# A change to a kernel

A Trainium2 kernel in raw Bass. Each change is traced through the code before it is run; then its result is given, and at the end why.

## The inputs

From the reference program:

~~~python
D_MODEL = 1024
BATCH = 1
SEQ = 1024
DEPTH = 2
DEC_BATCH = 8
DEC_SEQ = 8
PAST_LEN = 2048
PAGE_SIZE = 128
F32 = jnp.float32
N_EVEN = (DEPTH + 1) // 2
N_ODD = DEPTH // 2
GLA_HEADS = 4
GLA_DK = 64
GLA_DV = 128
GLA_GATE_RANK = 16
GLA_TAU = 16.0
GLA_CHUNK = 16
DSA_HEADS = 8
DSA_KV_HEADS = 2
DSA_GROUP = DSA_HEADS // DSA_KV_HEADS
HEAD_DIM = 64
IDX_HEADS = 8
IDX_DIM = 64
DSA_TOPK = 256
DSA_QBLOCK = 128
SWA_HEADS = 16
SWA_KV_HEADS = 4
SWA_GROUP = SWA_HEADS // SWA_KV_HEADS
WINDOW = 128
ROPE_THETA = 150000.0
D_FF = -(-8 * D_MODEL // (3 * 256)) * 256
ALPHA = (2.0 * DEPTH) ** 0.25
BETA = (8.0 * DEPTH) ** -0.25
LN_EPS = 1e-5
RMS_EPS = 1e-6
EVEN_COLS = (GLA_HEADS * GLA_DK, GLA_HEADS * GLA_DK, GLA_HEADS * GLA_DV, GLA_HEADS * GLA_DV, GLA_GATE_RANK,
             DSA_HEADS * HEAD_DIM, DSA_KV_HEADS * HEAD_DIM, DSA_KV_HEADS * HEAD_DIM,
             IDX_HEADS * IDX_DIM, IDX_DIM, IDX_HEADS)
EVEN_MIX = GLA_HEADS * GLA_DV + DSA_HEADS * HEAD_DIM
def setup_inputs(seed: int = 0) -> dict:
    key = jax.random.key(seed)
    ks = iter(jax.random.split(key, 32))
    nrm = lambda shape, scale: jax.random.normal(next(ks), shape, F32) * scale
    n_pages = PAST_LEN // PAGE_SIZE
    n_used = DEC_BATCH * n_pages
    n_pool = n_used + (n_used + 3) // 4
    perm = jax.random.permutation(next(ks), n_pool)
    page_table = perm[:n_used].reshape(DEC_BATCH, n_pages).astype(jnp.int32)
    return {
        "x_prompt": nrm((BATCH, SEQ, D_MODEL), 1.0),
        "x_sample": nrm((DEC_BATCH, DEC_SEQ, D_MODEL), 1.0),
        "cache_k": nrm((N_EVEN, n_pool, PAGE_SIZE, DSA_KV_HEADS, HEAD_DIM), 1.0),
        "cache_v": nrm((N_EVEN, n_pool, PAGE_SIZE, DSA_KV_HEADS, HEAD_DIM), 1.0),
        "cache_idx": nrm((N_EVEN, n_pool, PAGE_SIZE, IDX_DIM), 1.0),
        "state_gla": nrm((N_EVEN, DEC_BATCH, GLA_HEADS, GLA_DK, GLA_DV), 1.0),
        "state_swa_k": nrm((N_ODD, DEC_BATCH, WINDOW, SWA_KV_HEADS, HEAD_DIM), 1.0),
        "state_swa_v": nrm((N_ODD, DEC_BATCH, WINDOW, SWA_KV_HEADS, HEAD_DIM), 1.0),
        "page_table": page_table,
        "w_in_even": nrm((N_EVEN, D_MODEL, sum(EVEN_COLS)), D_MODEL ** -0.5),
        "gla_gate_w2": nrm((N_EVEN, GLA_GATE_RANK, GLA_HEADS * GLA_DK), GLA_GATE_RANK ** -0.5),
        "gla_gate_b": nrm((N_EVEN, GLA_HEADS * GLA_DK), 0.1),
        "gla_norm_g": 1.0 + nrm((N_EVEN, GLA_DV), 0.02),
        "w_out_even": nrm((N_EVEN, EVEN_MIX, D_MODEL), EVEN_MIX ** -0.5 * BETA),
        "w_in_odd": nrm((N_ODD, D_MODEL, sum(ODD_COLS)), D_MODEL ** -0.5),
        "swa_sinks": nrm((N_ODD, SWA_HEADS), 1.0),
        "w_out_odd": nrm((N_ODD, ODD_MIX, D_MODEL), ODD_MIX ** -0.5 * BETA),
        "ffn_w_gu": nrm((DEPTH, D_MODEL, 2 * D_FF), D_MODEL ** -0.5),
        "ffn_w_down": nrm((DEPTH, D_FF, D_MODEL), D_FF ** -0.5 * BETA),
        "ln_g": 1.0 + nrm((DEPTH, 2, D_MODEL), 0.02),
        "ln_b": nrm((DEPTH, 2, D_MODEL), 0.02),
    }
def setup_inputs(seed=0):
    import zlib
    import numpy as np
    out = dict(_drawn_inputs(seed))
    spreads = {}
    factors = {'gla_norm_g': 31.054,
     'swa_sinks': 8.0,
     'cache_k': 4.07,
     'cache_v': 3.288,
     'cache_idx': 3.466}
    for name, (base, spread) in spreads.items():
        noise = np.random.default_rng([zlib.crc32(name.encode()), seed]).standard_normal(out[name].shape)
        drawn = base * np.exp(spread * noise) if base else spread * noise
        out[name] = __import__('jax').numpy.asarray(drawn.astype(out[name].dtype))
    for name, factor in factors.items():
        out[name] = (out[name] * factor).astype(out[name].dtype)
    return out
~~~

## The kernel

This version passes the check below. Parts that the changes do not touch are left out, as marked.

~~~python
from contextlib import ExitStack
import math
import concourse.bass as bass
from concourse import mybir
ALU = mybir.AluOpType
ACT = mybir.ActivationFunctionType
AX_X = mybir.AxisListType.X
F32 = mybir.dt.float32
F32R = mybir.dt.float32r
BF16 = mybir.dt.bfloat16
I32 = mybir.dt.int32
U8 = mybir.dt.uint8
P = 128
D = 1024
# ... lines 15 to 17 left out
NT = SEQ // P
NTOK = SEQ + NS
TILES = NT + 1
# ... lines 21 to 26 left out
C_GQ, C_GK, C_GV, C_GR, C_GG, C_IK, C_IW, C_DK, C_DV, C_DQ, C_IQ, C_END = (
# ... lines 28 to 40 left out
BLOCK = [0, 1] + list(range(NT - 1, 1, -1))
AHEAD = 2
# ... lines 43 to 75 left out
def even_in(nc, st, A, C, O, x_tile, H, Hs):
    dq = halved([by_group(W_DQ)])
    PROJ = [(C_IQ, [(0, W_IQ, NP)]), (C_IQ + NP, [(0, W_IQ + NP, NP)]),
# ... lines 79 to 106 left out
    with ExitStack() as ctx:
# ... lines 108 to 121 left out
        t_done = sem("x_transposed")
# ... lines 123 to 145 left out
        def store_stage(sp, c, b):
            q, c0 = stage_no(c, b) % 4, PROJ[c][0] - C_GR
            rows2 = slice(2 * b * P, (2 * b + 2) * P)
            sp.dma_start(st.h_dram[rows2, c0:c0 + NP].rearrange("(t p) c -> p t c", p=P), stage[:, q, :, :]).then_inc(st_out[q], 16)
# ... lines 150 to 171 left out
        def projection_units(pe, c0, c1, done):
            for c in range(c0, c1):
                for k in range(KD):
                    pe.wait_ge(w_split, KD * c + k + 1)
                    for u in range(NB):
                        if k == 0 and c > c0:
                            pe.wait_ge(done, NB * (c - 1 - c0) + u + 1)
# ... lines 179 to 185 left out
        def evict(act, c, u, done):
# ... lines 187 to 191 left out
            c0, n = PROJ[c][0], width[c]
# ... lines 193 to 217 left out
        with ExitStack() as early, nc.Block() as block:
            isb = lambda n, s, d=F32: early.enter_context(nc.sbuf_tensor(f"idx_{n}", s, d))
# ... lines 220 to 232 left out
            num, num1, thr, more, ones = isb("num", [P, 1]), isb("num1", [P, 1]), isb("thr", [P, 1]), isb("more", [P, 1]), isb("ones", [P, 1])
# ... lines 234 to 240 left out
            dt_done, dt_relu, sum_done = isem("dots"), isem("relu"), isem("summed")
# ... lines 242 to 253 left out
            def _(sp):
                sp.dma_start(pages[:, :], A["page_table"].rearrange("(o a) b -> o (a b)", o=1)).then_inc(pin, 16)
                for i in range(TILES):
                    if i >= 2:
                        sp.wait_ge(t_done, 2 * (i - 1))
# ... lines 259 to 269 left out
                for c in range(1, CW + 1):
                    load_w(sp, c)
                    if c == 1:
                        load_index(sp, 1, 0, PAGES)
                        sp.wait_ge(t_done, 2 * TILES)
# ... lines 275 to 299 left out
            def _(pool):
                pool.wait_ge(pin, 16)
                load_index(pool, 0, 0, PAGES, 1)
                pool.wait_ge(t_done, 2 * TILES)
# ... lines 304 to 312 left out
            def _(pe):
                I64 = st.ident[0:NS, 0:NS]
                for i in range(TILES):
                    r = rows(i)
                    pe.wait_ge(x_in[i % 2], 16 * (i // 2 + 1))
                    for h in range(2):
# ... lines 319 to 325 left out
                        last.then_inc(t_done, 1)
# ... lines 327 to 352 left out
                def dots(m):
                    pe.wait_ge(it_copied, m + 1)
                    nc.tensor.matmul(work, query_of(m // NQ), ikT[:, m % 2, :], start=True, stop=True).then_inc(dt_done, 1)
# ... lines 356 to 387 left out
            def _(act):
                for j in range(2 * TILES):
                    act.wait_ge(t_done, j + 1)
# ... lines 391 to 495 left out
        t_done, t_act, gg_act = gsem("qk_transposed"), gsem("qk_copied"), gsem("gg_copied")
# ... lines 497 to 503 left out
        sq_done, ms_done, rs_done, y_done = gsem("sq_done"), gsem("ms_done"), gsem("rs_done"), gsem("y_done")
# ... lines 505 to 514 left out
        with nc.Block() as block:
            @block.sync
            def _(sp):
# ... lines 518 to 540 left out
                for i in range(NT):
                    sp.wait_ge(y_done, i + 1)
# ... lines 543 to 555 left out
            def _(pe):
# ... lines 557 to 560 left out
                def gate_inputs(i):
                    r = rows(i)
                    nc.tensor.transpose(misc[0:16, 256:256 + r], tile_of(i)[0:r, C_GG:C_GG + 16], st.ident[0:r, 0:r]).then_inc(gg_done, 1)
# ... lines 564 to 570 left out
                def qk_transposes(i):
                    r, T = rows(i), tile_of(i)
# ... lines 573 to 577 left out
                    last.then_inc(t_done, 1)
# ... lines 579 to 601 left out
                def outputs(i):
                    r, T = rows(i), tile_of(i)
# ... lines 604 to 616 left out
                def state_products(i, bank, kin_of):
                    T = tile_of(i)
# ... lines 619 to 670 left out
            def _(act):
# ... lines 672 to 685 left out
                def qk_copies(i):
                    r = rows(i)
                    act.wait_ge(t_done, i + 1)
# ... lines 689 to 694 left out
                def decays(i):
# ... lines 696 to 699 left out
                    if i < NT:
                        nc.scalar.activation(E, E, ACT.Exp, scale=1 / TAU).then_inc(e_done, 1)
                    else:
                        nc.scalar.activation(E[:, 0:4, :, 0:r], E[:, 0:4, :, 0:r], ACT.Exp, scale=1 / TAU)
                        nc.scalar.activation(E[:, NL, :, 0:r], E[:, NL, :, 0:r], ACT.Exp, scale=1 / TAU).then_inc(e_done, 1)
                def output_squares(i):
                    r = rows(i)
                    act.wait_ge(o_done, i + 1)
                    if i >= 1:
                        act.wait_ge(y_done, i)
# ... lines 710 to 721 left out
                def inverse_rms(i):
# ... lines 723 to 725 left out
                    nc.scalar.activation(rs[0:r, :], rs[0:r, :], ACT.Exp, scale=-0.5).then_inc(rs_done, 1)
# ... lines 727 to 783 left out
            def _(dve):
# ... lines 785 to 861 left out
                def gated_output(i):
                    r, T = rows(i), tile_of(i)
# ... lines 864 to 869 left out
                    ins.then_inc(y_done, 1)
# ... lines 871 to 877 left out
                for i in range(NT):
                    n = lv(i + 1)
                    for l in range(NL):
# ... lines 881 to 885 left out
                        elif l == 3:
# ... lines 887 to 889 left out
                        elif l == 4:
                            sums(i + 1)
                            differences(i + 1, 1, min(4, n))
                        elif l == 5 and n > 4:
# ... lines 894 to 909 left out
                dve.wait_ge(y_done, TILES)
def dsa_out(nc, st, A, C, O, YTs, hT, bias_ahead):
    HEADS = [(kv, g) for g in range(4) for kv in range(2)]
    HOLD_EVERY = 2
    NH, NO, RING_T, RING_X = len(HEADS), TILES, 4, 4
    W0, KI0 = C_GR, C_IK
    S0, RING_Q, RING_B = 2 + AHEAD, 3, 2 + AHEAD
    T_GR, T_DQ, T_END = 0, 512, 1024
    chunks = lambda t: -(-(t + 1) * P // 512)
    ptg = lambda s: -(-(BLOCK[s] + 1) // 4)
    out_tile = [NT] + BLOCK
    def passes(s):
# ... lines 922 to 937 stand in the diff
            return range(s * n // 2, (s + 1) * n // 2)
        return range(n) if searched(s) < NT else range(0)
# ... lines 940 to 948 stand in the diff
            if i >= 0:
                dots_before[(i, n)] = len(dot_no)
            for u in part:
                if u[0] == "dots":
                    d = len(dot_no)
                    dot_bank[u] = d % 4 if i < 0 else 2 * HEADS[n][0] + d % 2
                    dot_no[u] = d
                else:
                    pass_no[u] = len(pass_no)
    ahead = len([u for u in passes(-1) if u[0] != "dots"])
    dots_ahead = len([u for u in passes(-1) if u[0] == "dots"])
    for c in range(2):
        pass_no[("out", NT, c)] = len(pass_no)
    XN = 3
    slots = []
# ... lines 964 to 972 stand in the diff
        sb = lambda n, s, d=F32: ctx.enter_context(nc.sbuf_tensor(f"dsa_{n}", s, d))
        sem = lambda n: st.sem(f"dsa_{n}")
        HT, KI = sb("H", [P, RING_T, T_END]), sb("KI", [P, NT, C_DQ - KI0])
        KT, IKT = sb("KT", [P, SEQ]), sb("IKT", [P, SEQ])
        qT, iqT = sb("qT", [P, 2, 4, P]), sb("iqT", [P, 4, P])
        rel = sb("rel", [P, 4, 512])
# ... lines 979 to 982 left out
        IQ = sb("IQ", [P, RING_Q, 512])
        identb = sb("identb", [P, P], BF16)
        causal = sb("causal", [P, P])
        Pb, PT = sb("P", [P, 2, SEQ]), sb("PT", [P, 2, NT, P])
        mx, nm, sm, rs = sb("mx", [P, 2]), sb("nm", [P, 2]), sb("sm", [P, 2, NH]), sb("rs", [P, NH])
        wbuf, gb = sb("wo", [P, 2, KD, 512]), sb("gb", [P, 2, D])
        X, YT = sb("X", [P, RING_X, D]), sb("YT", [P, 2, KD, P])
# ... lines 990 to 996 left out
        p7_done, p7_read = sem("pass_done"), sem("pass_read")
        dot_done, dot_read, dots_added = sem("dots_done"), sem("dots_read"), sem("dots_added")
        b_done, weighted, search_begun, dot_scaled = sem("bias_ready"), sem("head_weights"), sem("search_begun"), sem("dots_scaled")
        s_done, m_done, e_done = sem("scores"), sem("max_done"), sem("probs")
        t_done, t_read = sem("slot_done"), sem("slot_read")
        o_done, y_done = sem("o_done"), sem("y_done")
# ... lines 1003 to 1006 left out
        def tile(s):
            return HT[:, s % RING_T, :]
# ... lines 1009 to 1012 left out
        def bank(name):
            return ps[:, 4 + number[name] % 2, :]
# ... lines 1015 to 1018 left out
        with nc.Block() as block:
            @block.sync
            def _(sp):
                sp.dma_start(causal[:, :], C["causal"]).then_inc(cin, 16)
                def load_h(s):
                    rows_of = slice(BLOCK[s] * P, (BLOCK[s] + 1) * P)
                    sp.dma_start(tile(s)[:, T_GR:T_DQ], st.h_dram[rows_of, C_GR - W0:C_GG - W0]).then_inc(h_in[s % RING_T], 16)
                    sp.dma_start(tile(s)[:, T_DQ:T_END], st.h_dram[rows_of, C_DQ - W0:C_IQ - W0]).then_inc(h_in[s % RING_T], 16)
# ... lines 1027 to 1049 left out
                for j in range(NO):
# ... lines 1051 to 1053 left out
                    if j + RING_T < NT:
                        sp.wait_ge(t_done, number[("y", j, 1)] + 1)
                        load_h(j + RING_T)
                    if S0 + RING_Q + j < NT:
                        sp.wait_ge(p7_done, pass_no[("iq", S0 + j)] + 1)
                        load_iq(S0 + RING_Q + j)
                    if j + RING_X < NO:
                        sp.wait_ge(saved, 16 * (j + 1))
                        sp.wait_ge(t_done, number[("x", j, 1)] + 1)
# ... lines 1063 to 1065 left out
            def _(pe):
                def slot_free(name):
                    n = number[name]
                    if n >= 2:
                        pe.wait_ge(t_read, n - 1)
                def bank7(u):
# ... lines 1072 to 1076 left out
                    if u[0] == "iq" or u[0] == "q":
                        if u[0] == "iq":
                            T = IQ[:, u[1] % RING_Q, :]
                            pe.wait_ge(iq_in[u[1] % RING_Q], 16 * ((u[1] - S0) // RING_Q + 1))
                        else:
                            T = tile(u[1])[:, T_DQ:T_DQ + 512]
                            wait_tile(pe, u[1])
                        for g in range(4):
                            last = nc.tensor.transpose(b7[:, g * P:(g + 1) * P], T[:, g * P:(g + 1) * P], st.ident[:, :])
                    elif u[0] == "out":
# ... lines 1087 to 1091 left out
                        elif c == 0:
                            pe.wait_ge(t_read, number[("y", j - 1, 1)] + 1)
                        for k in range(KD):
                            y = YTs[:, k, 0:r] if t == NT else YT[:, (j - 1) % 2, k, :]
                            last = nc.tensor.matmul(b7[0:r, :], y, wbuf[:, c, k, :], start=(k == 0), stop=(k == KD - 1))
                    else:
                        f, c0 = u[1], kcol(C_IK if u[0] == "index_keys" else C_DK)
                        pe.wait_ge(ki_in, 32)
                        for t in range(4):
                            last = nc.tensor.transpose(b7[:, t * P:(t + 1) * P], KI[:, 4 * f + t, c0:c0 + P], st.ident[:, :])
                    last.then_inc(p7_done, 1)
                def dots(u):
                    _, t, h, c = u
                    d, n = dot_no[u], min(512, (t + 1) * P - 512 * c)
                    nc.tensor.matmul(ps[:, dot_bank[u], 0:n], iqT[half(h % 2), h // 2, :],
                                     IKT[half(h % 2), 512 * c:512 * c + n], start=True, stop=True).then_inc(dot_done, 1)
                def scores(i, n):
                    kv, g = HEADS[n]
                    a = i * NH + n
                    if n == 0:
                        pe.wait_ge(b_done, i + 1 if i < 2 else max(2, i + 1 - AHEAD))
# ... lines 1113 to 1122 stand in the diff
                                         start=True, stop=False)
                        last = nc.tensor.matmul(ps[:, 2 * kv + c, 0:w], qT[half(kv), i % 2, g, :],
                                                KT[half(kv), 512 * c:512 * c + w], start=False, stop=True)
                    last.then_inc(s_done, 1)
                def transpose_probs(i, n):
                    a = i * NH + n
                    pe.wait_ge(e_done, a + 1)
                    for c in range(ptg(i)):
                        slot_free(("p", i, n, c))
                        for j in range(4 * c, min(4 * c + 4, BLOCK[i] + 1)):
                            last = nc.tensor.transpose(bank(("p", i, n, c))[:, (j % 4) * P:(j % 4 + 1) * P],
                                                       Pb[:, a % 2, j * P:(j + 1) * P], st.ident[:, :])
                        last.then_inc(t_done, 1)
                def values(i, n):
                    kv, g = HEADS[n]
                    a, h = i * NH + n, kv * 4 + g
                    pe.wait_ge(t_read, number[("p", i, n, ptg(i) - 1)] + 1)
                    if n == 0 and i >= 1:
                        pe.wait_ge(y_done, i)
                    v0 = kcol(C_DV) + kv * HD
                    for j in range(BLOCK[i] + 1):
                        last = nc.tensor.matmul(ps[:, 6, h * HD:(h + 1) * HD], PT[:, a % 2, j, :], KI[:, j, v0:v0 + HD],
                                                start=(j == 0), stop=(j == BLOCK[i]))
                    last.then_inc(o_done, 1)
                def x_transposes(j):
                    r = rows(out_tile[j])
                    pe.wait_ge(norm_done, j + 1)
                    for hf in range(2):
                        slot_free(("x", j, hf))
                        for k in range(4):
                            kk = 4 * hf + k
                            last = nc.tensor.transpose(bank(("x", j, hf))[:, k * P:k * P + r],
                                                       X[0:r, j % RING_X, kk * P:(kk + 1) * P], st.ident[0:r, 0:r])
                        last.then_inc(t_done, 1)
                def hold_clock(u, i):
                    w = min(512, (BLOCK[i] + 1) * P)
                    for _ in range(6 * 512 // w):
                        nc.tensor.matmul(ps[:, dot_bank[u], 0:w], identb[:, :], bias_of(i)[:, 0:w], start=True, stop=True)
                for u in passes(-1):
                    if u[0] == "dots":
                        if dot_no[u] >= 4:
                            pe.wait_ge(dot_read, dot_no[u] - 3)
                        if dot_no[u] == 0:
                            pe.wait_ge(p7_read, pass_no[("iq", S0)] + 1)
# ... lines 1167 to 1178 stand in the diff
                        for u in share[n][0]:
                            if u[0] == "dots":
                                if u[2:] == (0, 0):
                                    pe.wait_ge(p7_read, pass_no[("iq", BLOCK.index(u[1]))] + 1)
                                pe.wait_ge(dot_read, dot_no[u] - 1)
                                if dot_no[u] % HOLD_EVERY == 0:
                                    hold_clock(u, i)
                                dots(u)
# ... lines 1187 to 1199 stand in the diff
                x_transposes(NT)
            @block.scalar
            def _(act):
                def bank7(u):
                    if u[0] == "out":
                        return
                    if u[0] == "dots":
# ... lines 1207 to 1210 left out
                        nc.scalar.activation(rel[:, d % 4, 0:n], ps[:, dot_bank[u], 0:n], ACT.Relu).then_inc(dot_read, 1)
                        if u[2:] == (0, 0):
                            act.wait_ge(weighted, BLOCK.index(u[1]) - S0 + 1)
                        act.wait_ge(dot_read, d + 1)
                        nc.scalar.activation(rel[:, d % 4, 0:n], rel[:, d % 4, 0:n], ACT.Copy,
                                             scale=iws[:, u[2]:u[2] + 1]).then_inc(dot_scaled, 1)
                        return
                    act.wait_ge(p7_done, pass_no[u] + 1)
                    b7, full = pass_bank(u), pass_bank(u).rearrange("p (a t) -> p a t", a=4)
                    if u[0] == "iq":
                        nc.scalar.copy(iqT[:, :, :], full).then_inc(p7_read, 1)
                    elif u[0] == "index_keys":
                        nc.scalar.copy(IKT[:, 512 * u[1]:512 * (u[1] + 1)], b7).then_inc(p7_read, 1)
                    elif u[0] == "keys":
# ... lines 1225 to 1227 left out
                def exps(i, n):
                    kv, g = HEADS[n]
                    a, L = i * NH + n, (BLOCK[i] + 1) * P
                    act.wait_ge(m_done, a + 1)
                    if a >= 2:
                        j, m = (a - 2) // NH, (a - 2) % NH
                        act.wait_ge(t_done, number[("p", j, m, ptg(j) - 1)] + 1)
                    nc.scalar.activation(Pb[:, a % 2, 0:L], ps[:, 2 * kv:2 * kv + 2, :].rearrange("p b n -> p (b n)")[:, 0:L],
                                         ACT.Exp, bias=nm[:, a % 2:a % 2 + 1], scale=AS,
                                         accum_out=sm[:, i % 2, n:n + 1]).then_inc(e_done, 1)
                def copy_probs(i, n):
                    a = i * NH + n
                    if a >= 2:
                        act.wait_ge(o_done, a - 1)
                    for c in range(ptg(i)):
                        w = min(4, BLOCK[i] + 1 - 4 * c)
                        act.wait_ge(t_done, number[("p", i, n, c)] + 1)
                        nc.scalar.copy(PT[:, a % 2, 4 * c:4 * c + w, :],
                                       bank(("p", i, n, c))[:, 0:w * P].rearrange("p (a t) -> p a t", t=P)).then_inc(t_read, 1)
                def copy_x(j):
                    t = out_tile[j]
                    for hf in range(2):
                        act.wait_ge(t_done, number[("x", j, hf)] + 1)
                        nc.scalar.copy(hT[:, 4 * hf:4 * hf + 4, t * P:t * P + rows(t)],
                                       bank(("x", j, hf)).rearrange("p (k t) -> p k t", k=4)[:, :, 0:rows(t)]).then_inc(t_read, 1)
                def deviation(j):
                    r = rows(out_tile[j])
                    act.wait_ge(var_ready, j + 1)
                    nc.scalar.activation(rstd[0:r, j, :], mv[0:r, j, 1:2], ACT.Sqrt).then_inc(std_ready, 1)
                def scale(j):
                    r = rows(out_tile[j])
                    act.wait_ge(gained, j + 1)
# ... lines 1260 to 1284 stand in the diff
                copy_x(NT)
                act.wait_ge(t_read, len(slots))
            @block.gpsimd
            def _(pool):
                def add_dots(u):
                    _, t, h, c = u
# ... lines 1291 to 1300 left out
                    if h == 0:
                        if d > 0 and c == 0:
                            pool.wait_ge(search_begun, BLOCK.index(t) - S0)
# ... lines 1304 to 1311 left out
                for u in passes(-1):
                    if u[0] == "dots":
                        add_dots(u)
                pool.wait_ge(gain_in, 32)
                for i in range(NT):
                    if i >= 1:
                        shift(i - 1)
                    for n in range(NH):
                        for u in shares(i)[n][0]:
# ... lines 1321 to 1325 left out
            def _(dve):
# ... lines 1327 to 1332 left out
                def residual(u):
# ... lines 1334 to 1337 left out
                    dve.wait_ge(p7_done, pass_no[u] + 1)
# ... lines 1339 to 1341 left out
                def center(j):
                    r, x = rows(out_tile[j]), X[0:rows(out_tile[j]), j % RING_X, :]
                    dve.wait_ge(p7_read, pass_no[("out", j, 1)] + 1)
# ... lines 1345 to 1355 left out
                def top_round(s, k):
                    t = BLOCK[s]
                    L = (t + 1) * P
                    if k == 0:
                        dve.wait_ge(dots_added, dot_no[("dots", t, 7, chunks(t) - 1)] + 1)
# ... lines 1361 to 1368 left out
                def row_max(i, n):
                    kv, g = HEADS[n]
                    a, L = i * NH + n, (BLOCK[i] + 1) * P
                    dve.wait_ge(s_done, a + 1)
                    link(nc.vector.reduce_max(mx[:, a % 2:a % 2 + 1],
                                              ps[:, 2 * kv:2 * kv + 2, :].rearrange("p b n -> p (b n)")[:, 0:L], AX_X))
                    if a >= 2:
# ... lines 1376 to 1390 stand in the diff
                            if u[0] == "out":
                                residual(u)
                                if u[2] == 1:
                                    center(i)
                    dve.wait_ge(e_done, (i + 1) * NH)
                    link(nc.vector.reciprocal(rs[:, :], sm[:, i % 2, :]))
                    dve.wait_ge(o_done, (i + 1) * NH)
                    for kv in range(2):
                        ins = nc.vector.tensor_tensor(
                            T[:, T_DQ + kv * 256:T_DQ + (kv + 1) * 256].rearrange("p (g d) -> p g d", g=4),
                            ps[:, 6, kv * 256:(kv + 1) * 256].rearrange("p (g d) -> p g d", g=4),
                            rs[:, kv::2].unsqueeze(2).to_broadcast([P, 4, HD]), ALU.mult)
                    ins.then_inc(y_done, 1)
# ... lines 1404 to 1408 left out
def dsa_sample(nc, st, A, C, O, Hs, XT, bias_ahead):
    W0, W_KI, ROUNDS = C_GR, 2 * HD + 8, TOPK // 8
    dots = [(a, h, c) for a in range(AHEAD) for h in range(8) for c in range(-(-(BLOCK[2 + a] + 1) * P // 512))]
    EARLY = 10
    NB, NP_ = DEC_BATCH, DEC_BATCH // 2
    scr_y = nc.dram_tensor("scratch_y", (NS, 512), F32, kind="Internal").ap()
    n_pool = A["cache_k"].shape[1]
    with ExitStack() as ctx:
# ... lines 1417 to 1419 left out
        KI, IQ = sb("KI", [P, NT, W_KI]), sb("IQ", [P, AHEAD, 512])
# ... lines 1421 to 1429 left out
        Pb, PT = sb("P", [P, LK]), sb("PT", [P, PAGES + 1, P])
# ... lines 1431 to 1441 left out
        dot_done, dot_read, dot_added = sem("dots"), sem("dots_read"), sem("dots_added")
        spread = sem("spread_ready")
        kt_done, kt_act, kn_copied = sem("k_transposed"), sem("k_copied"), sem("k_new_copied")
        s_done, m_done, e_done, pt_done, pt_copied = (sem("scores"), sem("max"), sem("probs"), sem("p_transposed"),
                                                      sem("p_copied"))
        o_done, y_done, y_out, y_in, yt_done, yt_copied = (sem("o"), sem("y"), sem("y_out"), sem("y_in"),
# ... lines 1448 to 1459 left out
        with nc.Block() as block:
            @block.sync
            def _(sp):
# ... lines 1463 to 1480 left out
                sp.wait_ge(y_done, NP_ - 2)
# ... lines 1482 to 1484 left out
            def _(pool):
# ... lines 1486 to 1488 left out
                for p in range(NP_):
                    pool.wait_ge(y_done, p + 1)
# ... lines 1491 to 1499 left out
            def _(pe):
# ... lines 1501 to 1516 left out
                for d, (a, h, c) in enumerate(dots):
                    if d >= 4:
                        pe.wait_ge(dot_read, d - 3)
# ... lines 1520 to 1522 left out
                pe.wait_ge(dot_read, len(dots))
# ... lines 1524 to 1538 left out
                for p in range(NP_):
# ... lines 1540 to 1570 left out
                    if p >= 1:
                        pe.wait_ge(y_done, p)
# ... lines 1573 to 1584 left out
                for k in range(KD):
                    c0 = C_GR + k * P if k < 4 else C_DQ + (k - 4) * P
# ... lines 1587 to 1589 left out
            def _(act):
# ... lines 1591 to 1604 left out
                for d, (a, h, c) in enumerate(dots):
# ... lines 1606 to 1609 left out
                    nc.scalar.activation(rel[:, d % 4, 0:n], ps[:, 3 + d % 4, 0:n], ACT.Relu).then_inc(dot_read, 1)
# ... lines 1611 to 1642 left out
            def _(dve):
# ... lines 1644 to 1652 left out
                def add_dot(d):
# ... lines 1654 to 1656 left out
                    dve.wait_ge(dot_read, d + 1)
# ... lines 1658 to 1663 left out
                def search_round(a, k):
                    L = (BLOCK[2 + a] + 1) * P
                    if k == 0:
                        dve.wait_ge(dot_added, dots.index((a, 7, -(-L // 512) - 1)) + 1)
# ... lines 1668 to 1676 left out
                rounds = [(a, k) for a in range(AHEAD) for k in range(ROUNDS)]
                later, per = list(range(first, len(dots))), -(-(len(rounds) - EARLY) // NP_)
# ... lines 1679 to 1684 left out
                for p in range(NP_):
# ... lines 1686 to 1700 left out
                    ins.then_inc(y_done, 1)
class LayerNorm:
# ... lines 1703 to 1728 left out
    def act_scale(self, act, i):
# ... lines 1730 to 1732 left out
        self.nc.scalar.activation(x, x, ACT.Identity, scale=self.rstd[0:rows(i), i, :]).then_inc(self.scaled, 1)
# ... lines 1734 to 1846 left out
def ffn_down(nc, st, A, l, tag, aT, XT, y_out, place=None):
# ... lines 1848 to 1857 left out
    with ExitStack() as ctx:
# ... lines 1859 to 1868 left out
        added, t_done, t_copied, dch = sem("added"), sem("transposed"), sem("copied"), sem("dve_step")
# ... lines 1870 to 1887 left out
        with nc.Block() as block:
# ... lines 1889 to 1901 left out
            def _(pe):
# ... lines 1903 to 1918 left out
                def transposes(i):
                    pe.wait_ge(ln.norm_done, i + 1)
                    for h in range(2):
# ... lines 1922 to 1928 left out
                        last.then_inc(t_done, 1)
# ... lines 1930 to 1950 left out
            def _(act):
# ... lines 1952 to 1962 left out
                def copy_t(i):
                    for h in range(2):
                        j, r = 2 * i + h, rows(i)
                        act.wait_ge(t_done, j + 1)
# ... lines 1967 to 2194 left out
def swa_out(nc, st, A, C, O, H, YTs, hT):
    NU, NO = 4, TILES
# ... lines 2197 to 2199 left out
    slots = []
# ... lines 2201 to 2213 left out
    number = {name: n for n, name in enumerate(slots)}
# ... lines 2215 to 2219 left out
    with ExitStack() as ctx:
# ... lines 2221 to 2223 left out
        X = sb("X", [P, 4, D])
# ... lines 2225 to 2229 left out
        Pb, PT, YT = sb("P", [P, 2, 4, 2 * P]), sb("PT", [P, 2, 8, P]), sb("YT", [P, 2, KD, P])
# ... lines 2231 to 2235 left out
        t_done, t_act, t_dve = sem("slot_done"), sem("slot_read_act"), sem("slot_read_dve")
        s_done, m_done, e_done, ds_done, es_done = sem("scores"), sem("max"), sem("probs"), sem("sink_diff"), sem("sink_exp")
        o_done, y_done, mm_done, added = sem("o"), sem("y"), sem("mm_done"), sem("added")
        var_ready, std_ready, gained, scaled, norm_done = (sem("var_ready"), sem("std_ready"), sem("gained"), sem("scaled"),
                                                           sem("norm_done"))
        def bank(name):
            return ps[:, 4 + number[name] % 2, :]
# ... lines 2243 to 2250 left out
        with nc.Block() as block:
# ... lines 2252 to 2278 left out
            def _(pe):
                def slot_free(name):
                    n = number[name]
                    if n >= 2:
                        wait_read(pe, slots[n - 2])
                def q_and_k(i):
                    T = H[:, i, :]
# ... lines 2286 to 2298 left out
                def scores(i, u):
                    m, b, U = u // 2, u % 2, NU * i + u
                    w, k0, c0 = bands(i)
                    if u == 0:
                        wait_read(pe, ("q", i, 0))
                        wait_read(pe, ("q", i, 1))
                        wait_read(pe, ("k", i))
                    if U >= 2:
                        pe.wait_ge(e_done, U - 1)
                    o2 = [ps[:, 2 * (U % 2) + v, 0:2 * w] for v in range(2)]
                    for v in range(2):
                        nc.tensor.matmul(o2[v].rearrange("p (a n) -> p a n", a=2), identb[:, :],
                                         band[:, k0:k0 + w].unsqueeze(1).to_broadcast([P, 2, w]), start=True, stop=False,
                                         skip_group_check=True)
                    for g2 in range(2):
                        for v in range(2):
                            last = nc.tensor.matmul(o2[v][:, g2 * w:(g2 + 1) * w], qT[half(v), i % 2, 4 * m + 2 * b + g2, :],
                                                    KT[half(v), m, c0:c0 + w], start=False, stop=True, skip_group_check=True)
                    last.then_inc(s_done, 1)
# ... lines 2318 to 2343 left out
                def y_transposes(i, m):
                    pe.wait_ge(y_done, 2 * i + m + 1)
                    slot_free(("y", i, m))
                    for k in range(4):
                        last = nc.tensor.transpose(bank(("y", i, m))[:, k * P:(k + 1) * P],
                                                   H[:, i, SQ + (4 * m + k) * P:SQ + (4 * m + k + 1) * P], st.ident[:, :])
                    last.then_inc(t_done, 1)
# ... lines 2351 to 2423 left out
            def _(act):
                copy = nc.scalar.copy
                def exps(i, u):
                    U, w = NU * i + u, P * blocks(i)
                    act.wait_ge(m_done, U + 1)
                    if U >= 2:
                        act.wait_ge(t_done, number[("p", (U - 2) // NU, (U - 2) % NU, 1)] + 1)
                    for v in range(2):
                        for g2 in range(2):
                            q = heads(u, v) + g2
                            ins = nc.scalar.activation(Pb[:, U % 2, 2 * v + g2, 0:w], ps[:, 2 * (U % 2) + v, g2 * w:(g2 + 1) * w],
                                                       ACT.Exp, bias=nm[:, i % 2, q:q + 1], scale=AS,
                                                       accum_out=sm[:, i % 2, q:q + 1])
                    ins.then_inc(e_done, 1)
                    if u % 2 == 1:
                        m8 = slice(8 * (u // 2), 8 * (u // 2) + 8)
                        act.wait_ge(ds_done, 2 * i + u // 2 + 1)
                        nc.scalar.activation(es[:, i % 2, m8], es[:, i % 2, m8], ACT.Exp).then_inc(es_done, 1)
# ... lines 2442 to 2445 left out
                def scale(j):
                    r = rows(out_tile[j])
                    act.wait_ge(gained, j + 1)
                    nc.scalar.activation(X[0:r, j % 4, :], X[0:r, j % 4, :], ACT.Identity, scale=rstd[0:r, j, :]).then_inc(scaled, 1)
# ... lines 2450 to 2487 left out
            def _(dve):
# ... lines 2489 to 2498 left out
                def row_max(i, u):
                    U, w = NU * i + u, P * blocks(i)
                    q4 = slice(4 * u, 4 * u + 4)
                    b0 = 2 * (U % 2)
                    dve.wait_ge(s_done, U + 1)
                    if blocks(i) == 2:
                        link(nc.vector.reduce_max(mx[:, i % 2, q4], ps[:, b0:b0 + 2, :].rearrange("p b (g n) -> p (b g) n", g=2), AX_X))
                    else:
                        for v in range(2):
                            link(nc.vector.reduce_max(mx[:, i % 2, 4 * u + 2 * v:4 * u + 2 * v + 2],
                                                      ps[:, b0 + v, 0:2 * w].rearrange("p (g n) -> p g n", g=2), AX_X))
                    link(nc.vector.scalar_tensor_tensor(out=mx[:, i % 2, q4], in0=mx[:, i % 2, q4], scalar=AS, in1=sinks[:, q4],
                                                        op0=ALU.mult, op1=ALU.max))
                    nc.vector.tensor_scalar(nm[:, i % 2, q4], mx[:, i % 2, q4], -1.0, None, ALU.mult).then_inc(m_done, 1)
                    if u % 2 == 1:
                        m8 = slice(8 * (u // 2), 8 * (u // 2) + 8)
                        nc.vector.tensor_tensor(es[:, i % 2, m8], sinks[:, m8], mx[:, i % 2, m8], ALU.subtract).then_inc(ds_done, 1)
# ... lines 2516 to 2577 left out
def swa_sample(nc, st, A, C, O, H, XT):
    NB, NK = DEC_BATCH, P + DEC_SEQ
    scr = nc.dram_tensor("scratch_ys", (NS, D), F32, kind="Internal").ap()
    T = H[:, NT, :]
    with ExitStack() as ctx:
# ... lines 2583 to 2590 left out
        Pb, PT = sb("P", [P, NB, NK]), sb("PT", [P, NB, P])
# ... lines 2592 to 2596 left out
        s_done, m_done, e_done, pt_done, pt_copied = sem("scores"), sem("max"), sem("probs"), sem("pT"), sem("pT_copied")
        o_done, y_done, y_out, y_in, yt_done, yt_copied, stored = (sem("o"), sem("y"), sem("y_out"), sem("y_in"), sem("yT"),
# ... lines 2599 to 2743 left out
def rest(nc, st, A, C, O, hT, hs):
# ... lines 2745 to 2750 left out
    with ExitStack() as mix:
        H = mix.enter_context(nc.sbuf_tensor("H1", [P, TILES, SCOLS], F32))
# ... lines 2753 to 2787 left out
def build(nc, A, C, O):
    with ExitStack() as ctx:
        st = State(nc, ctx)
        st.ident = st.sbuf("ident", [P, P])
# ... lines 2792 to 2802 left out
        with ExitStack() as mix:
            Hs = mix.enter_context(nc.sbuf_tensor("Hs", [P, C_END], F32))
            with ExitStack() as mixp:
                H = mixp.enter_context(nc.sbuf_tensor("H", [P, NT, C_DK], F32))
# ... lines 2807 to 2861 left out
def kernel(**inputs):
# ... lines 2863 to 2876 left out
    for i, shape in enumerate(_OUTS):
        O.append(nc.dram_tensor(f"out_{i}_dram", shape, F32, kind="ExternalOutput").ap())
# ... lines 2879 to 2881 left out
~~~

## The check

Each version is built for the chip and then run in the instruction-level simulator with its race detector on. The run must end, and the outputs must be finite and agree with the reference within bounds. A version can fail by a data race, a semaphore race, a deadlock, NaN or inf, wrong values, a read of memory that it has not written, or a refusal by the build. The simulator fills memory that was never written with NaN and refuses most reads of bytes that still belong to an earlier tile. The race detector takes semaphore waits and drains, with what follows from them, as order. Queue order serves between TensorE's matmuls and transposes, except in the row-tile case below; on another engine it does not order a compute instruction's write after an earlier compute instruction's read, whatever the distance. It also counts as data races, when nothing orders them, two engines on one PSUM bank and 32-partition quadrant, reads included; two matmuls from different row tiles of one tiling mode into one bank and quadrant; and two Pool instructions in which different Q7 cores both read or both write the same 16 partitions, the cores being counted from each operand's start partition. A wait on an engine's compute instruction covers its earlier compute instructions. Most reads of SBUF or PSUM bytes last written under another tensor's name are refused, padding included.

## Change 1, to the kernel above

~~~diff
--- before.py
+++ after.py
@@ -922,16 +922,15 @@
         dots = lambda t, pairs: [("dots", t, 2 * g + v, c) for g in pairs for c in range(chunks(t)) for v in range(2)]
         if s < 0:
             return [("index_keys", 0), ("index_keys", 1), ("iq", S0), ("keys", 0), ("keys", 1), ("q", 0)] + dots(BLOCK[S0], range(4))
-        out = [("out", s, 0), ("out", s, 1)]
+        out, more = [("out", s, 0), ("out", s, 1)], []
         if s == 0:
-            out += [("iq", S0 + 1)] + dots(BLOCK[S0 + 1], range(2))
+            more = [("iq", S0 + 1)] + dots(BLOCK[S0 + 1], range(2))
         elif s == 1:
-            out += dots(BLOCK[S0 + 1], range(2, 4))
+            more = dots(BLOCK[S0 + 1], range(2, 4))
         elif s + S0 < NT:
-            out += [("iq", s + S0)] + dots(BLOCK[s + S0], range(4))
-        if s + 1 < NT:
-            out.append(("q", s + 1))
-        return out
+            more = [("iq", s + S0)] + dots(BLOCK[s + S0], range(4))
+        q = [("q", s + 1)] if s + 1 < NT else []
+        return q + more, out
     def rounds(s):
         n = TOPK // 8
         if s < 2:
@@ -940,9 +939,9 @@
     def searched(s):
         return S0 if s < 2 else S0 + s - 1
     def shares(s):
-        u, r = passes(s), rounds(s)
+        (u, out), r = passes(s), rounds(s)
         per, rper = 2 * -(-len(u) // (2 * NH)) if len(u) > NH else 1, -(-len(r) // NH)
-        return [(u[n * per:(n + 1) * per], r[n * rper:(n + 1) * rper]) for n in range(NH)]
+        return [(u[n * per:(n + 1) * per] + out[n - 1:n][:n], r[n * rper:(n + 1) * rper]) for n in range(NH)]
     pass_no, dot_no, dot_bank, dots_before = {}, {}, {}, {}
     for i in range(-1, NT):
         for n, part in enumerate([passes(i)] if i < 0 else [p for p, _ in shares(i)]):
@@ -964,9 +963,11 @@
     for i in range(NT):
         for n in range(NH):
             slots += [("p", i, n, c) for c in range(ptg(i))]
+            if n == 0 and i >= 1:
+                slots += [("y", i - 1, 0), ("y", i - 1, 1)]
             if n == XN and i >= 1:
                 slots += [("x", i - 1, 0), ("x", i - 1, 1)]
-        slots += [("y", i, 0), ("y", i, 1)]
+    slots += [("y", NT - 1, 0), ("y", NT - 1, 1)]
     slots += [("x", j, hf) for j in (NT - 1, NT) for hf in range(2)]
     number = {name: n for n, name in enumerate(slots)}
     with ExitStack() as ctx:
@@ -1113,10 +1114,12 @@
                         pe.wait_ge(p7_read, pass_no[("q", i)] + 1)
                     if a >= 2:
                         pe.wait_ge(e_done, a - 1)
-                    if n == 0:
-                        pe.wait_ge(dot_read, dots_before[(i, 0)])
+                    if n >= 1:
+                        pe.wait_ge(dot_read, dots_before[(i, n - 1)])
+                    elif i >= 1:
+                        pe.wait_ge(dot_read, dots_before[(i - 1, NH - 1)])
                     else:
-                        pe.wait_ge(dot_read, dots_before[(i, n - 1)])
+                        pe.wait_ge(dot_read, dots_before[(0, 0)])
                     for c in range(chunks(BLOCK[i])):
                         w = min(512, (BLOCK[i] + 1) * P - 512 * c)
                         nc.tensor.matmul(ps[:, 2 * kv + c, 0:w], identb[:, :], bias_of(i)[:, 512 * c:512 * c + w],
@@ -1167,12 +1170,23 @@
                         dots(u)
                     else:
                         bank7(u)
+                def y_transposes(i):
+                    T = tile(i)
+                    pe.wait_ge(y_done, i + 1)
+                    for hf in range(2):
+                        slot_free(("y", i, hf))
+                        for k in range(4):
+                            c0 = (T_GR, T_DQ)[hf] + k * P
+                            last = nc.tensor.transpose(bank(("y", i, hf))[:, k * P:(k + 1) * P], T[:, c0:c0 + P], st.ident[:, :])
+                        last.then_inc(t_done, 1)
+                scores(0, 0)
                 for i in range(NT):
-                    T, share = tile(i), shares(i)
-                    scores(i, 0)
+                    share = shares(i)
                     for n in range(NH):
                         if n + 1 < NH:
                             scores(i, n + 1)
+                        elif i + 1 < NT:
+                            scores(i + 1, 0)
                         transpose_probs(i, n)
                         if n == XN and i >= 1:
                             x_transposes(i - 1)
@@ -1187,13 +1201,9 @@
                             else:
                                 bank7(u)
                         values(i, n)
-                    pe.wait_ge(y_done, i + 1)
-                    for hf in range(2):
-                        slot_free(("y", i, hf))
-                        for k in range(4):
-                            c0 = (T_GR, T_DQ)[hf] + k * P
-                            last = nc.tensor.transpose(bank(("y", i, hf))[:, k * P:(k + 1) * P], T[:, c0:c0 + P], st.ident[:, :])
-                        last.then_inc(t_done, 1)
+                        if n == 0 and i >= 1:
+                            y_transposes(i - 1)
+                y_transposes(NT - 1)
                 bank7(("out", NT, 0))
                 x_transposes(NT - 1)
                 bank7(("out", NT, 1))
@@ -1260,25 +1270,35 @@
                     nc.scalar.activation(X[0:r, j % RING_X, :], X[0:r, j % RING_X, :], ACT.Identity, scale=rstd[0:r, j, :]).then_inc(scaled, 1)
                 for u in passes(-1):
                     bank7(u)
+                def copy_y(i):
+                    for hf in range(2):
+                        act.wait_ge(t_done, number[("y", i, hf)] + 1)
+                        if hf == 0 and i >= 2:
+                            act.wait_ge(p7_done, pass_no[("out", i - 1, 1)] + 1)
+                        nc.scalar.copy(YT[:, i % 2, 4 * hf:4 * hf + 4, :],
+                                       bank(("y", i, hf)).rearrange("p (a t) -> p a t", a=4)).then_inc(t_read, 1)
+                exps(0, 0)
                 for i in range(NT):
                     share = shares(i)
-                    exps(i, 0)
                     for n in range(NH):
                         copy_probs(i, n)
+                        if n == 0 and i >= 1:
+                            if i >= 2:
+                                scale(i - 1)
+                            copy_y(i - 1)
                         if n == XN and i >= 1:
                             copy_x(i - 1)
                         for u in share[n][0]:
                             bank7(u)
                         if n + 1 < NH:
                             exps(i, n + 1)
+                        elif i + 1 < NT:
+                            exps(i + 1, 0)
                     deviation(i)
-                    for hf in range(2):
-                        act.wait_ge(t_done, number[("y", i, hf)] + 1)
-                        if hf == 0 and i >= 2:
-                            act.wait_ge(p7_done, pass_no[("out", i - 1, 1)] + 1)
-                        nc.scalar.copy(YT[:, i % 2, 4 * hf:4 * hf + 4, :],
-                                       bank(("y", i, hf)).rearrange("p (a t) -> p a t", a=4)).then_inc(t_read, 1)
-                    scale(i)
+                    if i == 0:
+                        scale(0)
+                copy_y(NT - 1)
+                scale(NT - 1)
                 copy_x(NT - 1)
                 deviation(NT)
                 scale(NT)
@@ -1376,15 +1396,17 @@
                         dve.wait_ge(e_done, a - 1)
                     nc.vector.tensor_scalar(nm[:, a % 2:a % 2 + 1], mx[:, a % 2:a % 2 + 1], -AS, None,
                                             ALU.mult).then_inc(m_done, 1)
+                row_max(0, 0)
                 for i in range(NT):
                     T, share = tile(i), shares(i)
-                    row_max(i, 0)
                     for n in range(NH):
                         early = len(share[n][1]) // 2
                         for k in share[n][1][:early]:
                             top_round(searched(i), k)
                         if n + 1 < NH:
                             row_max(i, n + 1)
+                        elif i + 1 < NT:
+                            row_max(i + 1, 0)
                         for k in share[n][1][early:]:
                             top_round(searched(i), k)
                         for u in share[n][0]:
~~~

### Trace

1. The hunks, in order.
   - `passes`: for `s >= 0` it returns a pair, `q + more` and `out`. The query pass ("q", s+1) moves to the front.
   - `shares`: `u` is cut by `per`, and `out[n - 1:n][:n]` is added to share n.
   - `slots`: ("y", i-1, *) moves behind the ("p", i, 0, *) entries of the next tile (banks 4 and 5, `t_done`, `t_read`).
   - `scores`: a new `dot_read` wait for n == 0.
   - PE loop: `scores(i + 1, 0)` is issued in tile i at n = 7; `y_transposes(i - 1)` follows `values(i, 0)`.
   - ACT loop: `exps(i + 1, 0)` at n = 7; `scale(i - 1)` and `copy_y(i - 1)` after `copy_probs(i, 0)`, ahead of the share's passes.
   - DVE loop: `row_max(i + 1, 0)` at n = 7.

2. Constants: AHEAD = 2, S0 = 4, NT = 8, NH = 8, BLOCK = [0, 1, 7, 6, 5, 4, 3, 2]. For the out slice, n = 0 gives `out[-1:0]`, which is empty. n = 1 gives out 0, n = 2 gives out 1, and later n give nothing. Both out passes are placed once. `passes(-1)` still returns a flat list, and its printed users index it as such.

3. Shares by hand.
   - Tile 0: u = [q1, iq5, 8 dots], 10 entries, so `per = 2 * -(-len(u) // (2 * NH))` = 2. Share 0 is [q1, iq5].
   - Tile 1: u = [q2, 8 dots], 9 entries, per = 2. Share 0 is [q2, dot].
   - Tile 2: chunks(3) = 1, so u = [q3, iq6, 8 dots], per = 2. Share 0 is [q3, iq6].
   - Tile 3: the same form, [q4, iq7].
   - Tiles 4 to 6: u = [q], per = 1. Tile 7: u is empty.
   - Pass numbers: six ahead (0 to 5); q1 6, iq5 7, out 8 and 9; q2 10, out 11 and 12; q3 13, iq6 14.

4. Does the slot order match PE and ACT? The table has p(i,0), y(i-1,0), y(i-1,1), p(i,1), and so on. PE issues `transpose_probs(i, 0)`, then `y_transposes(i - 1)` at the end of n = 0. ACT runs `copy_probs(i, 0)`, then `copy_y(i - 1)`. Both follow the table, and the x slots at n = 3 also agree. The closing y(7), x(7), x(8) fit the tail.

5. May `scores(i + 1, 0)` overwrite a bank still in use? It writes banks 0 and 1 (kv = 0). The last dots there in tile i belong to share 6, before share 7 begins, and `pe.wait_ge(dot_read, dots_before[(i - 1, NH - 1)])` covers them with i shifted by one. The earlier scores of head 6 are covered by `pe.wait_ge(e_done, a - 1)`. For (0, 0), `dots_before[(0, 0)]` covers all ahead dots. No bank conflict here.

6. Are qT and sm safe? q(i+1) is copied into qT[(i+1) % 2] at n = 0 of tile i. ACT has then passed `copy_probs(i, 0)`, whose `t_done` comes from PE transposes after `scores(i - 1, 7)`; the Trainium skill's TensorE page says matmuls complete in program order. So the old readers are finished. `exps(i + 1, 0)` writes sm of the other parity; the DVE reciprocal of tile i-1 precedes `row_max(i + 1, 0)`, whose `m_done` ACT waits for. Closed.

7. Is `row_max(i + 1, 0)` safe on DVE? It needs `s_done` from scores issued by PE at the start of n = 7. Those need q(i+1), copied by ACT at n = 0 of tile i. No cycle arises through n = 7. `deviation(i)` now follows `exps(i + 1, 0)`, while `center(i)` ran at n = 2, so nothing circular appears there either.

8. Does PE share 0 complete before ACT needs the y transposes? In tile i, n = 0, the two orders are:
   - PE: `scores(i, 1)`, `transpose_probs(i, 0)`, the passes of share 0, `values(i, 0)`, `y_transposes(i - 1)`.
   - ACT: `copy_probs(i, 0)`, `scale(i - 1)` for i >= 2, `copy_y(i - 1)`, and only then `for u in share[n][0]: bank7(u)`.
   So ACT reads the share's passes after the y transposes, while PE issues the y transposes after all of the share's passes. This is harmless only if PE never waits within share 0 for ACT's read of a pass from that same share.

9. Tile 0: share 0 is [q1, iq5], but there is no `copy_y`, so ACT goes directly to q1 and iq5. Tile 1: share 0 is [q2, dot]. q2 follows out(1 of tile 0), already read by DVE. The dot is not (0, 0), since it belongs to heads 4 and up, so no iq wait applies; `dot_read, dot_no[u] - 1` asks for dots of tile 0 only. PE reaches `values(1, 0)` and `y_transposes(0)`. Tile 1 passes this point.

10. Tile 2: share 0 is [q3, iq6]. PE transposes q3 into its pass bank, then must write iq6. Do the two share a bank? The wait at the head of PE's `bank7` and `pass_bank` are left out. The printed lines give banks 0 to 3 to scores and dots, 4 and 5 to slots (`ps[:, 4 + number[name] % 2, :]`) and 6 to `values`, leaving bank 7. A pass of four 128-column fp32 transposes fills 512 columns; the PSUM page of the Trainium skill gives a bank exactly 512 fp32. So iq6 cannot sit beside q3, and PE must wait for `p7_read >= 14`, the read of pass 13. The kernel passed with out 0 directly followed by out 1, which needs the same guard.

11. Who gives `p7_read` for pass 13? ACT's copy of q3 in `bank7`, queued behind `copy_y(1)`. `copy_y(1)` waits `act.wait_ge(t_done, number[("y", 1, 0)] + 1)`. That increment comes from `y_transposes(1)`, queued on PE behind iq6. PE waits for ACT's q3 read; ACT waits for PE's y transposes. Neither queue can skip, and DVE's residuals start only at share 1, so no other engine supplies these counts. The cycle is closed.

12. Could a different failure come earlier? `scale(0)` at the end of tile 0 needs `gained`, whose DVE line is left out; `deviation(0)` precedes it, and y(0) needs only `values(0, 7)`, which precedes it on PE. x(0) at n = 3 of tile 1 needs `shift(0)` on Pool, after `scale(0)`. Pool's tile-1 dots follow that shift, and no ACT work before `scale(0)` depends on them. Ahead and tile-0 dots keep their order. Nothing printed fails before tile 2.

13. Weighing: slot order, bank reuse, qT, sm and the early scores hold. Tile 2, n = 0 holds a cycle on every schedule: iq6 on PE waits for ACT's q3 copy, which stands behind `copy_y(1)`, which waits for transposes behind iq6. The bank guard is an unseen piece, and without it iq6 would race the q3 read. The forecast is a hang in tile 2.

Verdict before the run: it deadlocks (chance of passing: 4 in 100).

### Result

The version deadlocked.

~~~text
DeadlockException: Deadlock detected!
simulate(): machine quiescent with 10 timeline(s) still parked — deadlock:
  Core 0: ACT waits for PE, PE waits for ACT.
  The program has branches, so an instruction said to be still to come may never run.
  Core 0: ACT is stuck at I-12390 (TensorCopy, kernel.py:1278): dsa_slot_done (Sem129) is 22 and must be >= 23. PE I-10747 (Matmult, kernel.py:1180) would add 1, but comes 18 instructions after I-10727, where PE is stuck; 107 more instructions would add to it.
  Core 0: PE is stuck at I-10727 (EventSemaphore, just before kernel.py:1086): dsa_pass_read (Sem118) is 13 and must be >= 14. ACT I-12394 (TensorCopy, kernel.py:1237) would add 1, but comes 2 instructions after I-12390, where ACT is stuck; 20 more instructions would add to it.
  Core 0: SP is stuck at I-10180 (DMACopy, kernel.py:1026): dsa_slot_done (Sem129) is 22 and must be >= 24. PE I-10747 (Matmult, kernel.py:1180) would add 1, but comes 18 instructions after I-10727, where PE is stuck; 107 more instructions would add to it.
  Core 0: PL is stuck at I-13031 (EventSemaphore, just before kernel.py:1324): dsa_dots_scaled (Sem125) i
~~~

## Trying a fix

Steps 8, 10 and 11 already found this cycle. ACT at 22 of 23 `dsa_slot_done` stands in `copy_y(1)`, since ("y", 1, 0) is number 22; PE at 13 of 14 `dsa_pass_read` holds iq6 until pass 13, q3, is read. SP waits downstream; the PL line is cut.

~~~diff
--- before.py
+++ after.py
@@ -1283,12 +1283,12 @@
                     for n in range(NH):
                         copy_probs(i, n)
-                        if n == 0 and i >= 1:
-                            if i >= 2:
-                                scale(i - 1)
-                            copy_y(i - 1)
+                        if n == 0 and i >= 2:
+                            scale(i - 1)
                         if n == XN and i >= 1:
                             copy_x(i - 1)
                         for u in share[n][0]:
                             bank7(u)
+                        if n == 0 and i >= 1:
+                            copy_y(i - 1)
                         if n + 1 < NH:
                             exps(i, n + 1)
~~~

ACT now reads share 0 before the y slots, as PE issues them, so q3 is freed for iq6. Slot order and `t_read` counts stay, and `copy_y` still precedes out 0 in share 1. `scale(i - 1)` stays ahead of the share, so Pool's `shift` cannot hold its dots in a new cycle. `copy_x` already precedes share 3 on both engines. The remaining risk is a race or wait in left-out lines that the hang hid. Chance of passing: 85 in 100.

The patched version passed the check.

The run confirms that the cycle is gone and that no second fault was hidden; the patched version was not run on a chip. The patch cures the fault: `copy_y(i - 1)` now follows the share's passes, as PE issues them. It gives up the early place of `copy_y` ahead of those passes; `scale(i - 1)` keeps its place, which no run tested alone. Moving PE's `y_transposes(i - 1)` ahead of the share's passes is another place to mend, not run.

## Why change 1 failed

The rule comes from the code and the message: each queue waits in its own order, so the consumer must take its reads in an order that frees the producer. Before the change, both engines placed y after all of the tile's shares, which protected these lines. A chip would hang as well: the Trainium skill's page on debugging hangs names unsatisfiable semaphore waits as a cause.

The trace in hindsight. Step 11 decided it, built on steps 8 and 10, with the counts recounted in step 3.

Step 5 is false in "belong to share 6": with 10 or 9 entries and `per` 2, shares 5 to 7 hold none of `u`, so the last dots in banks 0 and 1 belong to share 4. Its wait still covers them.

Step 12 is false in "y(0) needs only `values(0, 7)`": `y_transposes` waits for `y_done`, which DVE raises after `row_max(1, 0)`, the `e_done` wait, the reciprocal and the `o_done` wait.

Step 10 rested on the left-out head of PE's `bank7` and inferred the guard, which the message bears out. Step 12's doubt about `scale` closes as well, since ACT reached `copy_y(1)`. The pass of the patched version shows that the early scores, the `exps(i + 1, 0)` and the slot order could stay.

To carry over. When a block of waits and copies moves within the loop of one engine or of both, compare its place among the neighbouring passes on each engine, and trace the first trip in which the moved block runs and one share holds two passes through the same guarded bank: here tile 2, since tile 0 has such a share but no `copy_y`.
